# A change to a kernel

A Trainium2 kernel in raw Bass. Each change is traced through the code before it is run; then its result is given, and at the end why.

## The inputs

From the reference program:

~~~python
D_MODEL = 1024
BATCH = 1
SEQ = 256
DEPTH = 1
LRU_WIDTH = 512
LRU_BLOCKS = 8
LRU_BLOCK_DIM = LRU_WIDTH // LRU_BLOCKS
LRU_C = 8.0
CONV_WIDTH = 4
GDN_HEADS = 4
GDN_DK = 128
GDN_DV = 128
GDN_CHUNK = 64
SB_HEADS = 8
SB_DH = 64
SB_BLOCK = 128
GLA_HEADS = 4
GLA_DK = 128
GLA_DV = 128
GLA_GATE_RANK = 16
GLA_TAU = 16.0
GLA_CHUNK = 16
N_BRANCHES = 4
BRANCH_WIDTH = 512
N_EXPERTS = 16
N_GROUPS = 4
EXPERTS_PER_GROUP = N_EXPERTS // N_GROUPS
TOP_K = 2
D_EXPERT = 512
LN_EPS = 1e-5
NORM_EPS = 1e-6
DN_ALPHA = (2 * DEPTH) ** 0.25
DN_BETA = (8 * DEPTH) ** -0.25
IN_SPLITS = (
    LRU_WIDTH,
    3 * GDN_HEADS * GDN_DK,
    GDN_HEADS,
    GDN_HEADS,
    GDN_HEADS * GDN_DV,
    3 * SB_HEADS * SB_DH,
    GLA_HEADS * (2 * GLA_DK + GLA_DV),
    GLA_GATE_RANK,
    GLA_HEADS * GLA_DV,
    N_BRANCHES * D_MODEL,
)
D_IN = sum(IN_SPLITS)
_first_inputs = first_inputs
_narrow_inputs = first_inputs
DEPTH_2 = 2
N_MIXERS = 2
N_LAYERS_A = (DEPTH_2 + 1) // 2
def setup_inputs(seed=0):
    out = dict(first_inputs(seed))
    for name, value in second_inputs(seed + 1).items():
        if name != "x":
            out[name + "_2"] = value
    return out
def setup_inputs(seed=0):
    import zlib
    import numpy as np
    out = dict(_drawn_inputs(seed))
    spreads = {}
    factors = {'ada_b_2': 6.74,
     'pre_norm_2': 7.525,
     'post_norm_2': 8.0,
     'diff_lambda_2': 8.0,
     'diff_subln_2': 8.0}
    for name, (base, spread) in spreads.items():
        noise = np.random.default_rng([zlib.crc32(name.encode()), seed]).standard_normal(out[name].shape)
        drawn = base * np.exp(spread * noise) if base else spread * noise
        out[name] = __import__('jax').numpy.asarray(drawn.astype(out[name].dtype))
    for name, factor in factors.items():
        out[name] = (out[name] * factor).astype(out[name].dtype)
    return out
~~~

## The kernel

This version passes the check below. Parts that the changes do not touch are left out, as marked.

~~~python
import math
from collections import Counter
from contextlib import ExitStack
import numpy as np
import concourse.bass as bass
from concourse import mybir
F32 = mybir.dt.float32
I32 = mybir.dt.int32
F32R = mybir.dt.float32r
ALU = mybir.AluOpType
ACT = mybir.ActivationFunctionType
AX = mybir.AxisListType
S = 256
D = 1024
DT = D // 128
LRU, BRANCH, HEADS = 512, 512, 4
EXPERTS, D_EXPERT = 16, 512
GROUPS, IN_GROUP = 4, 4
TILES = S // 128 + GROUPS - 1
SLOTS = 128 * TILES
RUNS = TILES * IN_GROUP
# ... lines 22 to 30 left out
N_MOD = 9 * D
# ... lines 32 to 123 left out
def weight_loads(A):
# ... lines 125 to 134 left out
    def square(w):
        for r in range(0, D, 256):
# ... lines 137 to 145 left out
    for step, *which in STEPS:
# ... lines 147 to 149 left out
        elif step == "merge" or step == "merge_part" and which[1] == 0:
# ... lines 151 to 153 left out
            if d % 2 == 0:
                cols(w_in, C_MERGE + b * D + d * 128, 256)
# ... lines 156 to 163 left out
    marks = {"moe": len(out), "ada": ada_at, "proj": proj_at, "tail": tail_at}
    out += expert_units()
    for layer in range(2):
        for half in range(2):
            if half:
                mix = "dsa" if layer == 0 else "diff"
                first = marks["attention", layer] = len(out)
# ... lines 171 to 181 left out
            marks[layer, half] = len(out)
# ... lines 183 to 188 left out
    return out, marks
class Line:
    def __init__(self, eng, sem, own):
        self.eng, self.sem, self.own = eng, sem, own
# ... lines 193 to 201 left out
    def see(self, name, k=1):
        self.seen[name] += k
        self.eng.wait_ge(self.sem(name), self.seen[name])
    def mark(self, name, n=1):
        self.sent[name] += n
        self.eng.sem_inc(self.sem(name), n)
def build(nc, A, out):
    ctx = ExitStack()
    sems = {}
    def sem(name):
        if name not in sems:
            sems[name] = ctx.enter_context(nc.semaphore("s_" + name))
        return sems[name]
    def buf(name, *shape, dt=F32, ctx=ctx):
        return ctx.enter_context(nc.sbuf_tensor(name, list(shape), dt))
    loads, marks = weight_loads(A)
    moe = marks["moe"]
    split_no = {}
# ... lines 220 to 225 stand in the diff
    for first in (split_runs[0][0], split_runs[2][0]):
        k = split_no[first]
        split_no[first + 3], split_no[first + 4], split_no[first + 2] = k + 2, k + 3, k + 4
    lo_at = {n: 2 * (k + 1) for n, k in split_no.items()}
    def lo_wait(eng, n, r=0, back=0):
        eng.wait_ge(sem("w_lo"), r * 12 + (lo_at[n] - back))
    def is_wide(n):
        return any(a <= n < a + k and (n - a) % 3 < 2 for a, k in split_runs)
    mod = nc.dram_tensor("modulation", (2, N_MOD), F32, kind="Internal").ap()
    mod_raw = nc.dram_tensor("modulation_raw", (2, N_MOD), F32, kind="Internal").ap()
    def raw_rows(layer, q):
        n = 4 if q < 4 else 2
        return mod_raw[layer][q * 2048:q * 2048 + n * 512].rearrange("(j n) -> j n", n=512), 32 * n
    def quad_ends(layer, k):
        return sum(len(QUAD_UNITS[QUADS[l][j]]) for l, j in DRAINS[:DRAINS.index((layer, k)) + 1])
    with ctx:
        merged = buf("merged", 128, DT, S)
        m0 = ExitStack()
# ... lines 244 to 251 left out
        xs = buf("xs", 128, 2, D)
# ... lines 253 to 257 left out
        rowbc = buf("rowbc", 128, 4, D)
# ... lines 259 to 362 left out
        x_hi, x_lo = x_parts[:, 0, :, :], x_parts[:, 1, :, :]
# ... lines 364 to 373 left out
        own_no = buf("own_no", 128, TILES, ctx=m1)
# ... lines 375 to 377 left out
        to_token = buf("to_token", 128, TILES, S, dt=F32R, ctx=m1)
# ... lines 379 to 381 left out
        y_hi = buf("y_hi", 128, D, dt=F32R, ctx=m1)
        y_lo = buf("y_lo", 128, D, dt=F32R, ctx=m1)
# ... lines 384 to 396 left out
        first = marks["attention", 1]
# ... lines 398 to 403 left out
        h = buf("h", 128, 2, D, ctx=m2)
# ... lines 405 to 415 left out
        oT_d = proj[:, 0, 0:2048].rearrange("p (a b) -> p a b", b=S)
# ... lines 417 to 427 left out
        SUBLAYERS = ("ffn", "sparse", "ffn", "ffn", "differential", "ffn")
        LATE_DOWN = 0, 3
        SPARSE_WIDTHS = [256] * (A_IN // 256) + [A_IN % 256]
        ATTENTION_UNITS = {"sparse": -(-A_IN // 256) + ADA_UNITS - NEXT_ADA + D // 256, "differential": DIFF_IN // 256 + D // 256, "ffn": 0}
        def out_bank(n):
            return 0 if SUBLAYERS[n] == "differential" else 4
# ... lines 434 to 442 left out
        def _(sp):
# ... lines 444 to 446 left out
            for n in range(len(loads)):
# ... lines 448 to 451 left out
                else:
                    used = "wide_used" if is_wide(n) else "ada_used" if n in marks["ada"] else "unit_used"
# ... lines 454 to 460 left out
            for n, load in enumerate(loads):
                if n >= R:
                    sp.wait_ge(sem(after_unit[n - R][0]), after_unit[n - R][1])
                if n == moe:
                    sp.wait_ge(sem("tile_group"), 1)
                    group = [sp.value_load(tile_group[0:1, t:t + 1], min_val=0, max_val=GROUPS - 1) for t in range(TILES)]
# ... lines 467 to 477 left out
        def _(pool):
# ... lines 479 to 571 left out
            g.done(pool.iota(iota_i[:, 0:TILES], [[128, TILES]], 0, channel_multiplier=1))
            g.done(pool.tensor_copy(own_no[:, :], iota_i[:, 0:TILES]))
# ... lines 574 to 579 left out
            def mod_row(layer, k):
                return mod[layer][k * D:k * D + D]
            def load_pre(n):
                layer, sub = n // 3, n % 3
                if n:
                    pool.wait_ge(sem("xt_psum1"), 4 + 2 * n)
                else:
                    pool.wait_ge(sem("x_sorted"), 4 * TILES)
                load(pre_scale, mod_row(layer, 3 * sub + 1).partition_broadcast(128), "pre_here")
                load(pre_rows[:, 1, :], A["pre_norm_2"][layer][sub].partition_broadcast(128), "pre_here")
                g.see("pre_scaled")
                load(pre_shift, mod_row(layer, 3 * sub).partition_broadcast(1), "shift_here")
            load_pre(0)
            for n in range(6):
                layer, sub = n // 3, n % 3
                g.see("post_free")
                load(rowbc[:, 0, :], A["post_norm_2"][layer][sub].partition_broadcast(128), "post_here")
                load(rowbc[:, 1, :], mod_row(layer, 3 * sub + 2).partition_broadcast(128), "post_here")
# ... lines 598 to 606 left out
        def _(pe):
# ... lines 608 to 629 left out
            def turn_normed(n, i):
                if i == 0:
                    pe.wait_ge(sem("shift_here"), 16 * (n + 1))
                    if n == 0:
                        pe.wait_ge(sem("y_added"), 4 * TILES)
                for b in range(2):
                    for k in range(4):
                        c = (4 * b + k) * 128
                        mm(P[:, turn_bank(n) + 2 * i + b, k * 128:k * 128 + 128], pre_shift[:, c:c + 128], ones[0:1, :], start=k == 0, stop=False,
                           skip_group_check=True)
                t.see("turnable")
                for b in range(2):
                    for k in range(4):
                        c = (4 * b + k) * 128
                        x = mm(P[:, turn_bank(n) + 2 * i + b, k * 128:k * 128 + 128], h[:, i, c:c + 128], ident[:, :], start=False,
                               skip_group_check=True)
                    t.tell(x, "xt_psum%d" % b)
# ... lines 647 to 649 left out
            def square_out(lhs, name, turn_first, bank=4, ahead=lambda u: None, parts=None):
                def part(u, w, k, i):
                    for c in range(2):
                        o, q = P[:, bank + 2 * i + c, :], slice(c * 512, c * 512 + 512)
                        if parts:
                            x = mm3(o, lhs(2 * u + k, i), [p[:, k, q] for p in w], start=(u + k == 0), stop=(2 * u + k == 7))
                        else:
                            x = mm(o, lhs(2 * u + k, i), w[:, k, q], start=(u + k == 0), stop=(2 * u + k == 7))
                    return x
                def whole(u):
                    return take().rearrange("p (m n) -> p m n", n=D)
                unit_of = parts or whole
                for u in range(2):
                    ahead(u)
                    w = unit_of(u)
                    for k in range(2):
                        for i in range(2):
                            x = part(u, w, k, i)
                    t.tell(x, "unit_used")
                last = [unit_of(u) for u in (2, 3)] if parts is None else [None, None]
                for u in (2, 3):
                    ahead(u)
                    last[u - 2] = last[u - 2] or unit_of(u)
                    for k in range(2):
                        x = part(u, last[u - 2], k, 0)
                t.tell(x, name)
                for k in range(2):
                    x = part(2, last[0], k, 1)
                t.tell(x, "unit_used")
                part(3, last[1], 0, 1)
                turn_first()
                t.tell(part(3, last[1], 1, 1), name)
# ... lines 682 to 693 left out
            def split_unit(p, rows):
# ... lines 695 to 697 left out
                w = [part.rearrange("p (m n) -> p m n", n=256) for part in (wm_hi[:, p % 2, :], w_lo[:, n % R, :])]
                for k in range(2):
                    bank, r = proj_bank(), slice(k * 128, k * 128 + 128)
                    for d in range(DT):
                        if rows:
                            x = mm3(P[:, bank, 0:256], (xm_hi[:, d, r], xm_lo[:, d, r]), [part[:, d, :] for part in w],
                                    start=d == 0, stop=d == DT - 1)
                        else:
                            x = mm3(P[:, bank, 0:S], [part[:, d, r] for part in w], (xm_hi[:, d, :], xm_lo[:, d, :]),
# ... lines 707 to 909 left out
            def tail_weights(n, wide):
                lo_wait(pe, n)
                j = marks["tail"].index(n)
                return [w.rearrange("p (m n) -> p m n", n=wide) for w in (tail_hi[TAIL_PLACE[j]], w_lo[:, n % R, :])]
            def split_merge(bank, d, g, w):
                g = tail_weights(g, 256)
                for c in range(DT):
                    mm3(P[:, bank, 0:S], [part[:, c, (d % 2) * 128:(d % 2) * 128 + 128] for part in g], (xm_hi[:, c, :], xm_lo[:, c, :]),
# ... lines 918 to 921 left out
                for c in range(4):
                    x = mm3(P[:, bank, S:2 * S], [part[:, c, (d % 4) * 128:(d % 4) * 128 + 128] for part in w],
# ... lines 924 to 984 left out
            def first_mixer():
# ... lines 986 to 993 left out
                def out_rows(k, i):
                    if k == 1:
                        pe.wait_ge(sem("merged"), 4 * DT)
                    return [part[:, k, i * 128:i * 128 + 128] for part in (out_hi, out_lo)]
                square_out(out_rows, "mixer_out", lambda: turn_tile(0, "turnable"), ahead=lambda u: t.see("xm", 2), parts=lambda u: tail_weights(tail_unit(), D))
                fill_ada(5)
            def one_tile(o, i, w, arriving=False):
                r = slice(i * 128, i * 128 + 128)
                for d in range(DT):
                    if arriving and d % 4 == 0:
                        t.see("x_hi" if d else "x_hi0")
                    mm(o, x_hi[:, d, r], w[0][:, d, :], start=d == 0, stop=False)
                    mm(o, x_hi[:, d, r], w[1][:, d, :], start=False, stop=False)
                for d in range(DT):
                    if arriving and d % 4 == 0:
                        t.see("x_lo")
                    x = mm(o, x_lo[:, d, r], w[0][:, d, :], start=False, stop=d == DT - 1)
                return x
            def gate_up(f, w, gate, up, col, read):
                if read is not None:
                    pe.wait_ge(sem("hid"), read)
                for k, src in enumerate((gate, up)):
                    for d in range(DT):
                        x = mm3(P[0:w, f % 2, k * S:k * S + S], [part[:, d, col:col + w] for part in src],
                                (x_hi[:, d, :], x_lo[:, d, :]), start=d == 0, stop=d == DT - 1)
                return x
            def down(f, w, wd, row, ready, start, stop, tiles=(0, 1)):
                pe.wait_ge(sem("hid"), ready)
                for i in tiles:
                    for c in range(2):
                        x = mm3(P[:, 4 + 2 * i + c, :], [part[0:w, f, i * 128:i * 128 + 128] for part in (hid_hi, hid_lo)],
                                [part[0:w, row, c * 512:c * 512 + 512] for part in wd], start=start, stop=stop)
                return x
            def unit_at(n0, j, r, wide=256):
                lo_wait(pe, n0 + j, r)
                return [w[:, (n0 + j) % R, 0:(DT * wide if wide != D else UNIT)].rearrange("p (m n) -> p m n", n=wide)
                        for w in (w_hi, w_lo)]
            def first_tiles(n, n0, h0):
                wide = unit_at(n0, 0, 0), unit_at(n0, 1, 0)
                rows = 2 * (h0 // 22)
                for i in range(2):
                    if h0:
                        pe.wait_ge(sem("hid"), h0 + i - 1)
                    for k, src in enumerate(wide):
                        x = one_tile(P[:, i, k * S:k * S + S], i, src, arriving=k == 0)
                        if i + k == 0:
                            turn_normed(n, 1)
                    x.then_inc(sem("gu"), 1)
                wide = unit_at(n0, 3, 0), unit_at(n0, 4, 0)
# ... lines 1043 to 1050 left out
                wd = unit_at(n0, 2, 0, D)
                down(0, 128, wd, 0, h0 + 1, start=True, stop=False)
                down(1, 128, wd, 1, h0 + 2, start=False, stop=False).then_inc(sem("unit_used"), 1)
                down(2, 128, unit_at(n0, 5, 0, D), 0, h0 + 3, start=False, stop=False)
            def four_tiles(n0, r, h0):
                wide = [None, None]
                for f in range(4):
                    c = f // 2
                    if f % 2 == 0:
                        wide = unit_at(n0, 3 * c, r), unit_at(n0, 3 * c + 1, r)
                    gate_up(f, 128, wide[0], wide[1], (f % 2) * 128, r * 4 + (h0 + f - 1)).then_inc(sem("gu"), 1)
                    if f == 0:
                        wd = unit_at(n0 - R, 5, r, D)
# ... lines 1064 to 1066 left out
                    wd = unit_at(n0, 3 * (g // 2) + 2, r, D)
# ... lines 1068 to 1094 left out
            def slot_columns():
                t.see("sorting")
                for k in range(TILES):
# ... lines 1098 to 1107 left out
            def wide_half(name, s, half, bank):
                w = expert_unit(name, s, half)
                r = slice(s // IN_GROUP % 2 * 128, s // IN_GROUP % 2 * 128 + 128)
                for m in range(4):
                    c = 4 * half + m
                    x = mm3(P[:, bank, :], (x_hi[:, c, r], x_lo[:, c, r]), [part[:, m, :] for part in w],
# ... lines 1114 to 1124 left out
            def down_half(s, half):
# ... lines 1126 to 1128 left out
                for m in range(2):
                    j = 2 * half + m
                    for c in range(2):
                        x = mm3(P[:, 5 + c, :], (hid_hi[:, j, r], hid_lo[:, j, r]), [part[:, 2 * m + c, :] for part in w],
# ... lines 1133 to 1139 left out
            def experts():
# ... lines 1141 to 1154 left out
                for s in range(RUNS + 1):
                    k, e = s // IN_GROUP, s % IN_GROUP
                    gathering = e == 2 and k + 1 < TILES
                    scattering = e == 1 and 0 < k
                    if e == 3 and k + 1 < TILES:
# ... lines 1160 to 1162 left out
                    if s < RUNS:
# ... lines 1164 to 1177 left out
                        if scattering:
                            pe.wait_ge(sem("y_split"), k)
# ... lines 1180 to 1197 left out
                    if s:
                        pe.wait_ge(sem("run_hT"), s)
                        if (s - 1) % IN_GROUP == 0 and s > 1:
                            pe.wait_ge(sem("y_split"), (s - 1) // IN_GROUP)
# ... lines 1202 to 1206 left out
                pe.wait_ge(sem("y_split"), TILES)
                for b in range(4):
                    scatter(TILES - 1, b, b)
                unit[0] += len(expert_at)
            tiles_before = [0]
            def ffn(n):
# ... lines 1213 to 1217 left out
                wide = unit_at(m, 0, 0), unit_at(m, 1, 0)
                gate_up(0, 128, wide[0], wide[1], 0, k0 - 1).then_inc(sem("gu"), 1)
                gate_up(1, 128, wide[0], wide[1], 128, k0).then_inc(sem("gu"), 1)
                held, last = unit_at(m - R, 5, 0, D), unit_at(m, 2, 0, D)
# ... lines 1222 to 1229 left out
            def turns(pieces):
                for k in range(0, len(pieces), 4):
# ... lines 1232 to 1234 left out
                    part = pieces[k:k + 4]
                    for m, src in enumerate(part):
                        x = pe.transpose(P[:, 2 + q % 2, m * 128:m * 128 + 128], src, ident[:, :])
                    t.tell(x, "turn")
            def project(sub, widths, woven={}):
                places = PROJ_PLACES[SUBLAYERS[sub]]
                for n, (u, i) in enumerate(project_order(len(widths))):
                    w, width = unit_at(unit[0], places[u], 0), widths[u]
# ... lines 1243 to 1245 left out
                    if n == 0:
                        turn_normed(sub, 1)
# ... lines 1248 to 1250 left out
            def sparse(sub):
                project(sub, SPARSE_WIDTHS, WOVEN)
# ... lines 1253 to 1281 left out
                units = [(i, hg) for i in range(2) for hg in range(4)]
                def scores(n):
                    i, hg = units[n]
# ... lines 1285 to 1290 left out
                    for k in range(4):
                        hh = 4 * hg + k
# ... lines 1293 to 1298 left out
                for n, (i, hg) in enumerate(units):
# ... lines 1300 to 1320 left out
                square_out(lambda k, i: oT[:, k, i * 128:i * 128 + 128], "out", lambda: turn_normed(sub + 1, 0))
            dup2 = big[:, 0, :].rearrange("p (a b) -> p a b", b=128)
            def differential(sub):
                n0 = unit[0]
                project(sub, [256] * 8)
                values_from = t.sent["proj"]
                def values(n):
                    i, u = n // 4, n % 4
                    pe.wait_ge(sem("proj_out"), values_from + n)
                    w = unit_at(n0, 8 + u, 0)
# ... lines 1331 to 1336 left out
                units = [(i, hg) for i in range(2) for hg in range(4)]
                base_s = t.sent["s_psum"]
                def scores(n):
                    i, hg = units[n]
# ... lines 1341 to 1345 left out
                    for k in range(4):
                        hh, c = 2 * hg + k // 2, k % 2
# ... lines 1348 to 1352 left out
                def head_sums(hg, bank):
                    t.see("squares")
                    t.tell(mm(P[:, bank, :], ones[:, :], sq_o[:, hg * 512:hg * 512 + 512]), "square_sums")
                scores(0)
                scores(1)
                for n, (i, hg) in enumerate(units):
# ... lines 1359 to 1366 left out
                            head_sums(k, k)
                        head_sums(2, 3)
                    t.see("p_ready")
                    for k in range(2):
                        for j in range(i + 1):
                            x = pe.transpose(P[:, 2, (2 * k + j) * 128:(2 * k + j) * 128 + 128],
                                             pr_d[:, k, j * 128:j * 128 + 128], ident[:, :])
                    t.tell(x, "pt")
                    pe.wait_ge(sem("pt_out"), t.sent["pt"])
                    pe.wait_ge(sem("proj_out"), values_from + n + 1)
                    for k in range(2):
                        hh = 2 * hg + k
                        for j in range(i + 1):
                            x = mm(P[:, 4 + hh // 2, (hh % 2) * S + i * 128:(hh % 2) * S + i * 128 + 128],
                                   proj[:, j, 2048 + hh * 128:2048 + hh * 128 + 128], pT_d[:, 2 * k + j, :],
                                   start=j == 0, stop=j == i)
                    t.tell(x, "o_psum")
                unit[0] += 4
# ... lines 1385 to 1392 stand in the diff
            for n, kind in enumerate(SUBLAYERS):
                if n == 0 or SUBLAYERS[n - 1] == "ffn":
                    turn_normed(n, 0)
                {"ffn": ffn, "sparse": sparse, "differential": differential}[kind](n)
        @block.scalar
        def _(act):
            a = Line(act, sem, "act")
            def f(o, i, fn, name=None, **kw):
                a.done(act.activation(o, i, fn, **kw), name)
            def rsqrt(o, i, scale, eps, name=None):
                f(o, i, ACT.Ln, scale=scale, bias=eps)
                f(o, o, ACT.Exp, name, scale=-0.5)
            def take_xT(sub=None):
                a.see("xt_psum1", 2)
                bank = 4 if sub else 6
                for c in range(4, 8):
                    name = "xt_act" if c == 7 else None
                    src = P[:, bank:bank + 2, (c - 4) * 128:(c - 3) * 128]
                    dst = xT[:, c, :].rearrange("p (i s) -> p i s", i=2)
                    if sub is None:
                        f(dst, src, ACT.Copy, name)
                    else:
                        f(dst, src, ACT.Identity, name, scale=cols[:, V_LN_G + c:V_LN_G + c + 1], bias=cols[:, V_LN_B + c:V_LN_B + c + 1])
            def columns(n, i):
                a.see("xt_psum1")
                f(x_hi[:, 4:8, i * 128:i * 128 + 128], P[:, turn_bank(n) + 1 + 2 * i, :].rearrange("p (c s) -> p c s", s=128), ACT.Copy, "x_hi")
            def high(n0, js, r=0):
                for j in js:
                    if n0 + j in split_no:
                        slot, half = (n0 + j) % R, UNIT // 2
                        act.wait_ge(sem("unit%d" % slot), r * 16 + 16 * ((n0 + j) // R + 1))
                        for c in (0, half):
                            act.activation(w_hi[:, slot, c:c + half], ring[:, slot, c:c + half],
                                           ACT.Copy).then_inc(sem("w_hi"), 1)
            def out_tile(dst, fn=ACT.Copy, scale=1.0, width=S, used=None):
# ... lines 1428 to 1437 left out
            def a_cols():
# ... lines 1439 to 1441 left out
                f(wsm_parts[:, 0, :, 0:32].rearrange("p d (e n) -> p d e n", e=2), wsm[:, :, 8:24].unsqueeze(2).to_broadcast([128, DT, 2, 16]), ACT.Copy)
                f(wsm_parts[:, 0, :, 32:40], wsm[:, :, 0:8], ACT.Copy, "xm_hi")
            def ada_drain(layer, k):
# ... lines 1445 to 1449 left out
                f(ada_row[0:p, :], P[0:p, BANKS[layer][k], :], ACT.Copy, "ada_out")
# ... lines 1451 to 1458 left out
            def a_small():
                a.see("small_psum")
                f(lrT[:, :], P[0:16, 3, 0:S], ACT.Copy)
                f(tmpm[32:40, :], P[32:40, 3, 0:S], ACT.Copy, "beta_rows")
# ... lines 1463 to 1469 left out
            def high_proj(p):
                n = marks["proj"][p]
                act.wait_ge(sem("unit%d" % (n % R)), 16 * (n // R + 1))
                for c in (0, UNIT // 2):
                    act.activation(wm_hi[:, p % 2, c:c + UNIT // 2], ring[:, n % R, c:c + UNIT // 2], ACT.Copy).then_inc(sem("w_hi"), 1)
# ... lines 1475 to 1517 left out
            def a_c_z(hp):
# ... lines 1519 to 1522 left out
                f(c_zs[:, hp % 2, :, :], P[:, 2:4, 0:384], ACT.Copy, "c_act")
# ... lines 1524 to 1529 left out
            def a_c_out(hp):
                a.see("c_o")
                f(yT[2][:, hp, :], P[:, 6, 0:S], ACT.Copy, "y2")
# ... lines 1533 to 1554 left out
            def a_b_nat():
                a.see("b_nat")
                f(b_X[:, :, :], P[:, 6:8, :], ACT.Copy, "branch_act")
            def a_b_y(lv, half):
                a.see("b_Yp")
                f(b_Y[:, 4 * half:4 * half + 4, :], P[:, 2 + half, :].rearrange("p (h s) -> p h s", s=128), ACT.Copy, "b_Y")
            def a_b_uw():
                a.see("b_uw")
                f(b_u[:, :, :], P[:, 2:4, :], ACT.Copy)
                f(b_wT[:, :, :], P[:, 4:6, :], ACT.Copy, "branch_act")
# ... lines 1565 to 1574 left out
            def a_tail_hi(j):
                n, hi = marks["tail"][j], tail_hi[TAIL_PLACE[j]]
                act.wait_ge(sem("unit%d" % (n % R)), 16 * (n // R + 1))
                for c in (0, UNIT // 2):
                    act.activation(hi[:, c:c + UNIT // 2], ring[:, n % R, c:c + UNIT // 2], ACT.Copy).then_inc(sem("w_hi"), 1)
            def a_y_parts():
                act.wait_ge(sem("y1"), 1)
                f(y_parts[:, 0, :, :], yT[1][:, :, :], ACT.Copy, "xm_hi")
            def a_out_parts(d):
                act.wait_ge(sem("merged"), TAIL + d + 1)
                f(out_hi[:, d, :], merged[:, d, :], ACT.Copy, "xm_hi")
# ... lines 1586 to 1599 left out
            def silus(n0, tiles=range(4), r=0, h0=0, after=AFTER):
                for k in tiles:
# ... lines 1602 to 1607 left out
                    high(n0, after[k], r)
            tiles, unit = [0], [moe]
            def high_at(n):
                act.wait_ge(sem("unit%d" % (n % R)), 16 * (n // R + 1))
                for c in (0, UNIT // 2):
                    act.activation(w_hi[:, n % R, c:c + UNIT // 2], ring[:, n % R, c:c + UNIT // 2], ACT.Copy).then_inc(sem("w_hi"), 1)
            def sorted_rows(k, q, bank):
                a.see("x_sorted")
                r = slice(k % 2 * 128, k % 2 * 128 + 128)
                f(x_parts[:, :, 2 * q:2 * q + 2, r], P[:, bank, :].rearrange("p (h c s) -> p h c s", h=2, s=128), ACT.Copy, "x_taken")
            def y_high(k):
# ... lines 1619 to 1621 left out
                for c in range(2):
                    f(y_hi[:, c * 512:c * 512 + 512], P[:, 5 + c, :], ACT.Copy, "run_hi")
            def a_experts():
# ... lines 1625 to 1629 left out
                for i in range(2):
                    f(rows_hi[:, i, :, :], xs[:, i, :].rearrange("p (f c) -> p c f", c=DT), ACT.Copy, "rows_hi")
# ... lines 1632 to 1638 left out
                for s in range(RUNS + 1):
                    k, e = s // IN_GROUP, s % IN_GROUP
                    gathering = e == 2 and k + 1 < TILES
                    if s:
# ... lines 1643 to 1648 left out
                        f(hid_hi[:, :, r], P[:, 4, :].rearrange("p (j s) -> p j s", s=128), ACT.Copy, "run_hi")
# ... lines 1650 to 1675 left out
                high(unit[0], (0, 1))
                y_high(TILES - 1)
# ... lines 1678 to 1684 left out
            def row_squares(i):
                a.see("row")
                f(acc[:, i, :], xs[:, i, :], ACT.Square, accum_out=st[:, 8 + i:9 + i])
                f(st[:, 8 + i:9 + i], st[:, 8 + i:9 + i], ACT.Sqrt, "row_rs", scale=1 / D, bias=eps_ln[:, 1:2])
            def out_squares(n, i):
# ... lines 1690 to 1693 left out
                f(acc[:, i, 0:512], P[:, out_bank(n) + 2 * i, :], ACT.Square, "row_rs", accum_out=one)
                f(one, one, ACT.Identity, scale=1 / D, bias=eps_ln[:, 1:2])
                a.see("row")
                f(acc[:, i, 512:D], P[:, out_bank(n) + 1 + 2 * i, :], ACT.Square, accum_out=two)
                f(st[:, 16 + i:17 + i], two, ACT.Sqrt, "row_rs", scale=1 / D, bias=one)
# ... lines 1699 to 1716 left out
            def project_out(sub, k):
                widths = project_widths[SUBLAYERS[sub]]
                u, i = project_order(len(widths))[k]
                out_tile(proj[:, i, u * 256:u * 256 + widths[u]], width=widths[u], used=k in (2, 3) or k > 4 and k % 2 == 1)
            def a_ffn(n):
# ... lines 1722 to 1725 left out
                f(hid_hi[:, 0:2, :].rearrange("p a b -> p (a b)"), P[:, 2, :], ACT.Copy, "hid_first")
# ... lines 1727 to 1732 left out
            def turned(dsts):
                for dst in dsts:
# ... lines 1735 to 1737 left out
                    f(dst, P[:, 2 + k % 2, 0:n * 128].rearrange("p (a b) -> p a b", b=128), ACT.Copy, "turned")
# ... lines 1739 to 1744 left out
            def a_project(sub):
                units = len(project_widths[SUBLAYERS[sub]])
                places = PROJ_PLACES[SUBLAYERS[sub]]
                ahead = 2 if SUBLAYERS[sub] == "sparse" else 3
                high(unit[0], (places[2],))
                for k in range(2 * units):
                    if ahead == 3 and k % 2 == 0:
                        high(unit[0], (places[k // 2 + 3],))
                    if k:
                        project_out(sub, k)
                    if ahead == 2 and k % 2 == 0 and 3 <= k // 2 + 2 < units:
                        high(unit[0], (places[k // 2 + 2],))
            def a_sparse(n):
# ... lines 1758 to 1777 left out
                softmax_exps(0, 0, bigs)
                for n in range(8):
                    i, hg = n // 4, n % 4
                    if n < 7:
                        softmax_exps(n + 1, (n + 1) // 4, bigs)
                    if n in (2, 4):
                        ada_drain(1, 1 + n // 2)
                    for j in range(i + 1):
                        a.see("pt")
                        f(pT[:, j, :, :], P[:, 2 + a.sent["pt_out"] % 2, :].rearrange("p (a b) -> p a b", b=128), ACT.Copy, "pt_out")
                    a.see("o_psum")
                    f(oT[:, 2 * hg:2 * hg + 2, i * 128:i * 128 + 128],
                      P[:, 4 + n % 2, 0:S].rearrange("p (a b) -> p a b", b=128), ACT.Copy, "o_out")
                ada_drain(1, 4)
                high(unit[0] + ATTENTION_UNITS["sparse"], range(3))
            def values_out(n):
                i, u = n // 4, n % 4
                a.see("proj")
                f(proj[:, i, 2048 + u * 256:2304 + u * 256], P[:, 3 if n else 7, 0:256], ACT.Copy, "proj_out")
                if i:
                    a.mark("unit_used")
            def a_differential(n):
                a_project(n)
                values_out(0)
                high(unit[0], (11,))
                a.see("lam_in")
                f(st[:, 56:58], st[:, 56:58], ACT.Exp, "lam_exp")
                for i in range(2):
                    r = slice(i * 128, i * 128 + 128)
                    turned([qT_d[:, 0:4, r], qT_d[:, 4:8, r], kT_d[:, 0:4, r], kT_d[:, 4:8, r]])
                def head_roots(hg, fn):
                    o = sq_o[:, hg * 512:hg * 512 + 512]
                    if fn == ACT.Ln:
                        a.see("square_sums")
                        bank = (0, 1, 3, 4)[hg]
                        f(o, P[:, bank, :], ACT.Ln, scale=1 / 128, bias=eps_ln[:, 1:2])
                    else:
                        f(o, o, ACT.Exp, "o_rs", scale=-0.5)
                softmax_exps(0, 0, bigs_d)
                for n in range(8):
                    i, hg = n // 4, n % 4
                    if n < 7:
                        softmax_exps(n + 1, (n + 1) // 4, bigs_d)
                        values_out(n + 1)
                    else:
                        for k in range(3):
                            head_roots(k, ACT.Ln)
                    a.see("pt")
                    src = P[:, 2, :].rearrange("p (k j b) -> p k j b", k=2, j=2)
                    f(pT_d.rearrange("p (k j) b -> p k j b", j=2)[:, :, 0:i + 1, :], src[:, :, 0:i + 1, :], ACT.Copy, "pt_out")
                    if n == 7:
                        for k in range(3):
                            head_roots(k, ACT.Exp)
# ... lines 1831 to 1838 stand in the diff
            take_xT()
            f(xm_hi[:, 4:8, :], xT[:, 4:8, :], ACT.Copy, "xm_hi")
            for step, *which in STEPS:
                if step in act_steps:
                    act_steps[step](*which)
            layer_norm_rs(2)
            a_experts()
            for n, kind in enumerate(SUBLAYERS):
                {"ffn": a_ffn, "sparse": a_sparse, "differential": a_differential}[kind](n)
                unit[0] += ATTENTION_UNITS[kind]
                turnover(n, kind)
        @block.vector
        def _(dve):
            v = Line(dve, sem, "dve")
            def tt(o, x, y, op, name=None):
                v.done(dve.tensor_tensor(o, x, y, op), name)
            def ts(o, x, s1, s2=None, op0=ALU.mult, op1=None, name=None):
                v.done(dve.tensor_scalar(o, x, s1, s2, op0, op1) if s2 is not None else
# ... lines 1857 to 1867 left out
            def take_xT(sub=None):
                v.see("xt_psum0", 2)
                bank = 2 if sub else 4
                for c in range(4):
# ... lines 1872 to 1874 left out
                    if sub is None:
# ... lines 1876 to 1878 left out
            def columns(n, i):
# ... lines 1880 to 1882 left out
                copy(x_hi[:, 0:4, r], p[0], "x_hi0")
                tt(x_lo[:, 0:4, r], p[0], x_hi[:, 0:4, r].bitcast(F32), ALU.subtract, "x_lo")
                v.see("x_hi")
                tt(x_lo[:, 4:8, r], p[1], x_hi[:, 4:8, r].bitcast(F32), ALU.subtract, "x_lo")
            def low(n0, js, r=0):
                for j in js:
                    n = n0 + j
                    if n in split_no:
                        slot, half = n % R, UNIT // 2
                        for q, c in enumerate((0, half)):
                            dve.wait_ge(sem("w_hi"), r * 12 + (2 * split_no[n] + q + 1))
                            dve.tensor_tensor(w_lo[:, slot, c:c + half], ring[:, slot, c:c + half],
                                              w_hi[:, slot, c:c + half].bitcast(F32), ALU.subtract).then_inc(sem("w_lo"), 1)
            def rope_angles():
# ... lines 1897 to 1909 left out
                for c in range(2):
# ... lines 1911 to 1913 left out
                    ts(k, k, magic, None, ALU.subtract)
# ... lines 1915 to 1920 left out
            def v_cols():
# ... lines 1922 to 1925 left out
                tt(lo, wsm[:, :, 8:24].unsqueeze(2).to_broadcast([128, DT, 2, 16]), hi.bitcast(F32), ALU.subtract)
                tt(wsm_parts[:, 1, :, 32:40], wsm[:, :, 0:8], wsm_parts[:, 0, :, 32:40].bitcast(F32), ALU.subtract, "xm")
# ... lines 1928 to 1957 left out
            def low_proj(p):
                n = marks["proj"][p]
                for q, c in enumerate((0, UNIT // 2)):
                    dve.wait_ge(sem("w_hi"), 2 * split_no[n] + q + 1)
                    dve.tensor_tensor(w_lo[:, n % R, c:c + UNIT // 2], ring[:, n % R, c:c + UNIT // 2],
                                      wm_hi[:, p % 2, c:c + UNIT // 2].bitcast(F32), ALU.subtract).then_inc(sem("w_lo"), 1)
# ... lines 1964 to 2010 left out
            def v_d_gate():
# ... lines 2012 to 2023 left out
                tt(d_kd[:, :, :].rearrange("p h (c k) -> p (h c) k", k=16), B4[:, :, 15:16].to_broadcast([128, 64, 16]), B4, ALU.subtract, "branch_dve")
# ... lines 2025 to 2060 left out
            def v_b_decay():
# ... lines 2062 to 2066 left out
                tt(b_dm[:, :, :], P[:, 2:4, :].rearrange("p i (h s) -> p (i h) s", s=128), along(small[:, 72:80], 128), ALU.subtract)
                ts(b_dm[:, :, :], b_dm[:, :, :], 0.0, None, ALU.min, name="b_dif")
                tt(small[:, 80:88], small[:, 80:88], small[:, 72:80], ALU.subtract, "b_st")
# ... lines 2070 to 2074 left out
            def v_b_kk():
# ... lines 2076 to 2079 left out
                tt(b_XT[:, :, :], over(ident[:, :], 8), b_XT[:, :, :], ALU.subtract, "b_dve")
# ... lines 2081 to 2099 left out
            def v_b_xy(lv, half):
                u = slice(4 * half, 4 * half + 4)
                v.see("b_XY")
                if lv < 5:
                    tt(b_X[:, u, :], b_X[:, u, :], P[:, 4 + half, :].rearrange("p (h s) -> p h s", s=128), ALU.subtract, "b_dve")
                tt(b_XT[:, u, :], b_XT[:, u, :], P[:, 6 + half, :].rearrange("p (h s) -> p h s", s=128), ALU.subtract,
# ... lines 2106 to 2111 left out
            def v_b_w(c):
# ... lines 2113 to 2118 left out
                tt(b_vn[r, :, :], b_u[r, 4 * i:4 * i + 4, :], P[r, 2, :].rearrange("p (h s) -> p h s", s=128), ALU.subtract, "b_dve")
# ... lines 2120 to 2148 left out
            def v_tail_lo(j):
                n, hi = marks["tail"][j], tail_hi[TAIL_PLACE[j]]
                for q, c in enumerate((0, UNIT // 2)):
                    dve.wait_ge(sem("w_hi"), 2 * split_no[n] + q + 1)
                    dve.tensor_tensor(w_lo[:, n % R, c:c + UNIT // 2], ring[:, n % R, c:c + UNIT // 2],
                                      hi[:, c:c + UNIT // 2].bitcast(F32), ALU.subtract).then_inc(sem("w_lo"), 1)
            def v_y_parts():
                v.see("xm_hi")
                tt(y_parts[:, 1, :, :], yT[1][:, :, :], y_parts[:, 0, :, :].bitcast(F32), ALU.subtract, "xm")
            def v_out_parts(d):
                v.see("xm_hi")
                tt(out_lo[:, d, :], merged[:, d, :], out_hi[:, d, :].bitcast(F32), ALU.subtract, "xm")
# ... lines 2161 to 2174 left out
            def row_scale(i, src, name=None):
                v.see("row_rs")
                recip(st[:, 4 + i:5 + i], st[:, 4 + i:5 + i])
                ts(xs[:, i, :], src[:, i, :], st[:, 2 * i:2 * i + 1], st[:, 4 + i:5 + i], ALU.subtract, ALU.mult, name)
            def route():
# ... lines 2180 to 2212 left out
                past = srt[:, 28:28 + 4 * TILES].rearrange("p (k g) -> p k g", g=4)
                tt(past, along(slot_no[:, 0:TILES], 4), over(ends, TILES), ALU.is_ge)
                v.done(dve.tensor_reduce(srt[:, 48:48 + TILES], past, AX.X, ALU.add))
                ts(srt[:, 48:48 + TILES], srt[:, 48:48 + TILES], float(GROUPS - 1), None, ALU.min)
                copy(tile_group[:, 0:TILES], srt[:, 48:48 + TILES], "tile_group")
                tt(base, ends, c, ALU.subtract)
# ... lines 2219 to 2225 left out
                for i in range(2):
                    tt(rows_lo[:, i, :, :], xs[:, i, :].rearrange("p (f c) -> p c f", c=DT), rows_hi[:, i, :, :].bitcast(F32), ALU.subtract,
# ... lines 2228 to 2240 left out
            def hidden(k, r, h0, done=0):
                n = 2 * (h0 + k)
                for part in (hid_hi, hid_lo) if done else ():
                    ts(part[0:done, k, :], ones256[0:done, :], 0.0)
# ... lines 2245 to 2250 left out
                dve.tensor_tensor(hid_lo[done:128, k, :], x, hi.bitcast(F32), ALU.subtract).then_inc(sem("hid"), 1)
# ... lines 2252 to 2254 left out
            def low_at(n):
                for q, c in enumerate((0, UNIT // 2)):
                    dve.wait_ge(sem("w_hi"), 2 * split_no[n] + q + 1)
                    dve.tensor_tensor(w_lo[:, n % R, c:c + UNIT // 2], ring[:, n % R, c:c + UNIT // 2],
                                      w_hi[:, n % R, c:c + UNIT // 2].bitcast(F32), ALU.subtract).then_inc(sem("w_lo"), 1)
            def y_low(k):
                v.see("run_hi", 2)
                for c in range(2):
                    tt(y_lo[:, c * 512:c * 512 + 512], P[:, 5 + c, :], y_hi[:, c * 512:c * 512 + 512].bitcast(F32), ALU.subtract,
                       "y_split" if c else None)
# ... lines 2265 to 2269 left out
            def v_experts():
# ... lines 2271 to 2284 left out
                for k in range(TILES):
                    ts(to_token[:, k, :], P[:, 4, 0:S], own_no[:, k:k + 1], None, ALU.is_equal,
                       name="slots_read" if k == TILES - 1 else None)
                for s in range(RUNS + 1):
                    k, e = s // IN_GROUP, s % IN_GROUP
                    scattering = e == 1 and 0 < k < TILES
                    if s:
                        if scattering:
                            y_low(k - 1)
                        v.see("run_hi")
                        r = slice((s - 1) % 2 * 128, (s - 1) % 2 * 128 + 128)
                        tt(hid_lo[:, :, r], P[:, 4, :].rearrange("p (j s) -> p j s", s=128), hid_hi[:, :, r].bitcast(F32),
                           ALU.subtract, "run_hT")
# ... lines 2298 to 2331 left out
                low(unit[0], (0, 1))
                y_low(TILES - 1)
# ... lines 2334 to 2358 left out
            def out_rows(n, i):
                v.see("out")
                tt(h[:, i, 512:D], P[:, out_bank(n) + 1 + 2 * i, :], rowbc[:, 1, 512:D], ALU.mult, "row")
                v.see("row_rs")
                tt(h[:, i, 0:512], P[:, out_bank(n) + 2 * i, :], rowbc[:, 1, 0:512], ALU.mult)
# ... lines 2364 to 2387 left out
            def v_ffn(n):
                h0, n0 = tiles[0], unit[0]
                for i in range(2):
                    dve.wait_ge(sem("silu"), h0 + i + 1)
                    tt(hid[:, i, :], silu[:, i, :], P[:, i, S:2 * S], ALU.mult, "hid_rows")
                    low(n0, FIRST_AFTER[n in LATE_DOWN][i])
                v.see("hid_first")
                dve.sem_inc(sem("hid_part"), 4)
                dve.tensor_tensor(hid_lo[:, 0:2, :].rearrange("p a b -> p (a b)"), P[:, 2, :],
                                  hid_hi[:, 0:2, :].rearrange("p a b -> p (a b)").bitcast(F32), ALU.subtract).then_inc(sem("hid"), 2)
                for k in (2, 3):
                    hidden(k, 0, h0)
                    low(n0, AFTER[k])
# ... lines 2401 to 2403 left out
                with dve.Fori(0, 4) as r:
                    for k in range(4):
                        hidden(k, r, h0 + 4)
                        low(n0 + 6, AFTER[k], r)
                if n < 5:
                    in_gain(n + 1)
                for k in range(2):
                    hidden(k, 0, h0 + 20, 0 if k else FF_DONE)
                    low(n0 + 30, LAST_AFTER[k])
                tiles[0] += 22
                unit[0] += 3 * FF_GROUPS
            def apply_rope(i, c0, heads):
# ... lines 2416 to 2423 left out
                tt(x1, w[0], w[1], ALU.subtract)
# ... lines 2425 to 2458 left out
            def v_sparse(sub):
                low(unit[0], PROJ_PLACES["sparse"][2:])
# ... lines 2461 to 2474 left out
                out_gain(sub, "sparse")
                in_gain(sub + 1)
# ... lines 2477 to 2494 left out
                for n in range(8):
                    i, hg = n // 4, n % 4
# ... lines 2497 to 2508 left out
                low(unit[0] + ATTENTION_UNITS["sparse"], range(3))
# ... lines 2510 to 2512 left out
            def v_differential(sub):
                low(unit[0], range(2, 10))
# ... lines 2515 to 2518 left out
                low(unit[0], (10, 11))
# ... lines 2520 to 2524 left out
                tt(st[:, 58:59], st[:, 56:57], st[:, 57:58], ALU.subtract)
                ts(st[:, 58:59], st[:, 58:59], LAM_INIT, None, ALU.add)
                out_gain(sub, "differential")
                in_gain(sub + 1)
                v.done(dve.memset(hid[:, 0, 0:128], 0.0))
                copy(hid[:, 0, 128:256], causal_neg[:, :])
                ts(st[:, 59:60], cols[:, V_SUB:V_SUB + 1], 1.0 - LAM_INIT)
                mask = hid[:, 0, 128:256], hid[:, 0, :]
                masked_rows(0, 0, mask[0], bigs_d)
                for n in range(8):
                    i, hg = n // 4, n % 4
                    kw = 128 * (i + 1)
                    if n < 7:
                        masked_rows(n + 1, (n + 1) // 4, mask[(n + 1) // 4], bigs_d)
                    big_n, c = row_parts(n, bigs_d)
                    ts(st[:, c + 1:c + 4:2], st[:, c + 1:c + 4:2], st[:, 58:59])
                    for k in range(2):
                        ts(big_n[:, 2 * k + 1, 0:kw], big_n[:, 2 * k + 1, 0:kw], st[:, c + 1 + 2 * k:c + 2 + 2 * k])
                    if n >= 1:
                        dve.wait_ge(sem("pt"), pt_count(8) + n)
# ... lines 2545 to 2554 stand in the diff
            copy(xm_hi[:, 0:4, :], xT[:, 0:4, :])
            tt(xm_lo[:, 0:4, :], xT[:, 0:4, :], xm_hi[:, 0:4, :].bitcast(F32), ALU.subtract)
            v.see("xm_hi")
            tt(xm_lo[:, 4:8, :], xT[:, 4:8, :], xm_hi[:, 4:8, :].bitcast(F32), ALU.subtract, "xm")
            for step, *which in STEPS:
                if step in dve_steps:
                    dve_steps[step](*which)
            for i in range(2):
                v.see("mixer_out")
                if i:
                    v.mark("unit_used")
                else:
                    dve.wait_ge(sem("ln_here"), 80)
                stt(xs[:, i, :], xs[:, i, :], 2 * DN_ALPHA, two_banks(4 + 2 * i), ALU.mult, ALU.add)
                row_stats(i, xs)
                row_scale(i, xs, "turnable")
            dve.wait_ge(sem("ln_here"), 80)
# ... lines 2572 to 2577 left out
def kernel(**inputs):
# ... lines 2579 to 2586 left out
    out = nc.dram_tensor("out", (1, S, D), F32, kind="ExternalOutput").ap()
    build(nc, aps, out)
    return run_bass_kernel_spmd(nc, [arrays], core_ids=[0]).results[0]["out"]
~~~

## The check

Each version is built for the chip and then run in the instruction-level simulator with its race detector on. The run must end, and the outputs must be finite and agree with the reference within bounds. A version can fail by a data race, a semaphore race, a deadlock, NaN or inf, wrong values, a read of memory that it has not written, or a refusal by the build. The simulator fills memory that was never written with NaN and refuses most reads of bytes that still belong to an earlier tile. The race detector takes semaphore waits and drains, with what follows from them, as order. Queue order serves between TensorE's matmuls and transposes, except in the row-tile case below; on another engine it does not order a compute instruction's write after an earlier compute instruction's read, whatever the distance. It also counts as data races, when nothing orders them, two engines on one PSUM bank and 32-partition quadrant, reads included; two matmuls from different row tiles of one tiling mode into one bank and quadrant; and two Pool instructions in which different Q7 cores both read or both write the same 16 partitions, the cores being counted from each operand's start partition. A wait on an engine's compute instruction covers its earlier compute instructions. Most reads of SBUF or PSUM bytes last written under another tensor's name are refused, padding included.

## Change 1, to the kernel above

~~~diff
--- before.py
+++ after.py
@@ -220,6 +220,7 @@
     expert_at = {u: moe + k for k, u in enumerate(expert_units())}
     split_runs = [(marks[l, h], 3 * FF_GROUPS) for l in range(2) for h in range(2)]
     attention_units = {marks["attention", l] + k for l, kind in enumerate(("sparse", "differential")) for k in PROJ_PLACES[kind]}
+    attention_units |= {marks["attention", 1] + 12 + k for k in range(4)}
     for n in range(len(loads)):
         if n in marks["proj"][WHOLE:] or n in marks["tail"] or n in attention_units or any(a <= n < a + k for a, k in [(moe, len(expert_at))] + split_runs):
             split_no[n] = len(split_no)
@@ -1385,8 +1386,13 @@
                 def ahead(u):
                     if u == 1:
                         head_sums(3, 4)
-                    t.see("o_normed")
-                square_out(lambda k, i: oT_d[:, k, i * 128:i * 128 + 128], "out", lambda: turn_normed(sub + 1, 0), out_bank(sub), ahead)
+                    pe.wait_ge(sem("y_split"), TILES + u + 1)
+                def out_unit(u):
+                    w = unit_at(unit[0], 0, 0, D)
+                    unit[0] += 1
+                    return w
+                square_out(lambda k, i: [part[:, k, i * 128:i * 128 + 128] for part in (x_hi, x_lo)], "out", lambda: turn_normed(sub + 1, 0),
+                           out_bank(sub), ahead, out_unit)
             t.see("consts")
             first_mixer()
             experts()
@@ -1831,8 +1837,16 @@
                     a.see("o_psum")
                     if i:
                         f(sq_o[:, hg * 512:hg * 512 + 512], P[:, 4 + hg, :], ACT.Square, "squares")
+                    if n == 6:
+                        high(unit[0], (12,))
                 head_roots(3, ACT.Ln)
                 head_roots(3, ACT.Exp)
+                for hg in range(4):
+                    a.see("o_normed")
+                    f(x_hi[:, 2 * hg:2 * hg + 2, :], oT_d[:, 2 * hg:2 * hg + 2, :], ACT.Copy, "run_hi")
+                    if hg == 1:
+                        high(unit[0], (13,))
+                high(unit[0], (14, 15))
                 high(unit[0] + ATTENTION_UNITS["differential"], range(3))
             a.see("consts")
             table(ACT.Copy)
@@ -2545,10 +2559,20 @@
                     for k in range(2):
                         stt(pr_d[:, k, 0:kw], big_n[:, 2 * k, 0:kw], st[:, c + 2 * k:c + 2 * k + 1], big_n[:, 2 * k + 1, 0:kw],
                             ALU.mult, ALU.subtract, "p_ready" if k else None)
-                for hg in range(4):
+                low(unit[0], (12,))
+                def normed(hg):
                     v.see("o_rs")
                     stt(oT_d[:, 2 * hg:2 * hg + 2, :].rearrange("p a b -> p (a b)"), sq_o[:, hg * 512:hg * 512 + 512], st[:, 59:60],
                         P[:, 4 + hg, :], ALU.mult, ALU.mult, "o_normed")
+                normed(0)
+                for hg in range(4):
+                    if hg < 3:
+                        normed(hg + 1)
+                    v.see("run_hi")
+                    tt(x_lo[:, 2 * hg:2 * hg + 2, :], oT_d[:, 2 * hg:2 * hg + 2, :], x_hi[:, 2 * hg:2 * hg + 2, :].bitcast(F32), ALU.subtract, "y_split")
+                    if hg == 1:
+                        low(unit[0], (13,))
+                low(unit[0], (14, 15))
                 low(unit[0] + ATTENTION_UNITS["differential"], range(3))
             v.see("consts")
             take_xT()
~~~

### Trace

1. The hunks, in order.
 - Build: `attention_units` gains `marks["attention", 1] + 12 + k`, k = 0..3. The differential sublayer's four output units get a `split_no`, which shifts the later `w_hi`/`w_lo` counts.
 - PE: `ahead(u)` now waits `y_split` ≥ `TILES + u + 1` where it saw `o_normed`. `out_unit` fetches `(w_hi, w_lo)` pairs, and the left operand becomes `(x_hi, x_lo)`. Output banks stay 0..3, because `out_bank` gives 0 for differential.
 - ACT: `high(unit[0], (12,))` at n == 6. After `head_roots(3, ...)`, a loop over hg sees `o_normed`, copies `oT_d` to `x_hi` and tells `run_hi`; `high` of 13 sits inside it, and 14, 15 follow it.
 - DVE: `low` of 12, a `normed` function run one head group ahead, `run_hi` seen, `x_lo` written and `y_split` told; `low` of 13, 14 and 15.

2. Numbering of the split units. `DIFF_IN // 256 + D // 256` covers 12 projection units and 4 output units: the values use `unit_at(n0, 8 + u, 0)`, u = 0..3, so the outputs are 12..15. `split_no[n] = len(split_no)` is given in rising n. ACT converts places 3..10 in `a_project`, then 11, then 12 at n == 6, 13 in the new loop, 14 and 15, then the next sublayer's `range(3)`. DVE takes `range(2, 10)`, (10, 11), 12, 13, (14, 15), `range(3)`. Both orders match the numbering. The override for `split_runs[0]` and `split_runs[2]` only permutes inside those runs. The shift is consistent.

3. Unit indices on PE. `project` leaves `unit[0]` eight further on, as the printed `unit[0] += 4` for the values and `8 + u` from `n0` suggest, so `unit[0]` is n0 + 12 when `square_out` starts. Each `out_unit` reads `unit_at(unit[0], 0, 0, D)` and adds one: units 12, 13, 14, 15. ACT's and DVE's `unit[0]` stays at the base until `ATTENTION_UNITS[kind]` is added, so 12..15 name the same units there. With `wide == D` the view is `0:UNIT`, m by 1024, which fits `p[:, k, q]`, q a 512-column slice.

4. Could `high` of 12 overwrite a `w_hi` slot still being read? With the R = 6 that the `r * 12` step implies, unit 12 shares a slot with unit 6. `high` waits for the load of unit 12, and sp waits on `after_unit[n - R]` before that load. The counts in `after_unit` are in left-out lines. By the printed marks, the projection units are marked in `project_out` and values units 8..11 by `values_out`, n = 4..7. Units 12 and 13 need 6 and 7 released; 14 and 15 need 8 and 9. All those marks precede the tail of `a_differential`, so nothing printed blocks these loads.

5. Operands. `x_hi` and `x_lo` are indexed `[:, c, 0:256]` with c up to 7 elsewhere, so `[:, 2*hg:2*hg+2, :]` fits `oT_d`'s 256-column groups. The copies are SBUF to SBUF on ACT and the subtraction is SBUF to SBUF on DVE, which the `columns` code also uses. `mm3` takes pairs on both sides. No illegal operand is visible.

6. Values already on the reused semaphores. `y_low` tells `y_split` once per call (`"y_split" if c else None`). Its calls are `y_low(k - 1)` for k = 1..4 and `y_low(TILES - 1)`. With TILES = 256 // 128 + 3 = 5, that is 5 increments, and PE waits for exactly `TILES` at the end of `experts`. So `ahead(0)` waits for 6 and `ahead(1)` for 7; the 6th comes only from the new DVE loop at hg = 0.
 For `run_hi`, ACT tells 20 from `hid_hi` (s = 1..20) and two from each of 5 `y_high` calls, 30 in all on the printed lines. DVE sees 20 and 5 × 2, also 30. The new `v.see("run_hi")` at hg = 0 therefore waits for the 31st, which is ACT's `x_hi` copy for hg = 0.

7. Is the order on ACT compatible with that? After the n loop ACT runs:
 `head_roots(3, ACT.Ln)`
 `head_roots(3, ACT.Exp)`
 `for hg in range(4): a.see("o_normed"); f(x_hi..., "run_hi")`.
 The Ln branch begins with `a.see("square_sums")`. The n == 7 branch already took three (`for k in range(3): head_roots(k, ACT.Ln)`), so this one waits for the fourth. Skill page "PSUM" puts ScalarE's queue as strict FIFO, and a wait in that stream holds the following instructions, so no `x_hi` copy starts before the fourth `square_sums`.

8. Who gives the fourth `square_sums`? Only `head_sums` tells it. The weave in the unit loop gives `head_sums(k, k)` and `head_sums(2, 3)`; ACT's bank tuple `(0, 1, 3, 4)` puts groups 0, 1, 2 there, and group 3 in bank 4. `head_sums(3, 4)` stands in `ahead` under `if u == 1`. `square_out` runs `for u in range(2): ahead(u); w = unit_of(u); ...`, so `ahead(0)` precedes `ahead(1)` in the PE stream.

9. First trip of `square_out` by hand. `ahead(0)`: u is 0, so no `head_sums`; `pe.wait_ge(sem("y_split"), 6)`. PE stands there until DVE writes `x_lo` for hg = 0. DVE after the n loop: `low(12)`, `normed(0)` (o_rs 1 exists), then hg = 0: `normed(1)` (o_rs 2 exists), `v.see("run_hi")` for 31. ACT stands in `head_roots(3, ACT.Ln)` for `square_sums` 4.
 So PE waits for DVE's `y_split` 6, DVE waits for ACT's `run_hi` 31, and ACT waits for PE's `square_sums` 4, which PE would issue only after its present wait. Each increment lies behind another engine's blocked wait: a closed ring.

10. Can a count open the ring? In the old form, `ahead(0)` saw the first `o_normed`, which needed only `o_rs` 1 from ACT's n == 7 work, so PE went on to `head_sums(3, 4)`. The new condition adds ACT's split copy between them, and that copy is queued behind group 3's roots. An extra increment of `run_hi` or `y_split` in left-out lines could open it, but the printed counts of 30 and 5 balance with their waits, and PE's `wait_ge(sem("y_split"), TILES)` agrees.

11. Remaining places. `head_sums(3, 4)` writes bank 4, which `normed(0)` reads; the `y_split` 6 wait would follow `normed(0)` on DVE, so that order would hold. Bank 4 + 3 is read by `normed(3)`, and the output banks 0..3 are disjoint from banks 4..7. The roots read banks 0, 1 and 3, and DVE's `o_rs` waits put those reads before the `y_split` that would admit the output matmuls of group 0 and 1 for the first two banks; bank 3's read for group 2 precedes ACT's later work. No race is seen before the stop.

12. Weighing. The numbering, indices, slots and operands close. The ring of step 9 is met on every schedule, since each engine's own program order fixes it and no data race was found earlier. The forecast is a hang at the start of the differential sublayer's output projection.

Verdict before the run: it deadlocks (chance of passing: 3 in 100).

### Result

The version deadlocked.

~~~text
DeadlockException: Deadlock detected!
simulate(): machine quiescent with 9 timeline(s) still parked — deadlock:
  Core 0: DVE waits for ACT, ACT waits for PE, PE waits for DVE.
  The program has branches, so an instruction said to be still to come may never run.
  Core 0: DVE is stuck at I-16677 (TensorTensor, kernel.py:1868): s_run_hi (Sem244) is 30 and must be >= 31. ACT I-13084 (Activation, kernel.py:1407) would add 1, but comes 4 instructions after I-13079, where ACT is stuck; 3 more instructions would add to it.
  Core 0: ACT is stuck at I-13079 (Activation, kernel.py:1407): s_square_sums (Sem161) is 6 and must be >= 7. PE I-9894 (Matmult, kernel.py:618) would add 1, but comes 25 instructions after I-9868, where PE is stuck.
  Core 0: PE is stuck at I-9868 (EventSemaphore, just before kernel.py:618): s_y_split (Sem200) is 5 and must be >= 6. DVE I-16677 (TensorTensor, kernel.py:1868) would add 1, but DVE is stuck at it; 3 more instructions would add to it.
  Core 0: SP is stuck at I-999 (DMACopy, kernel.py:472): s_unit_used (Sem108) is 108 and must be >= 109. ACT I-13134 (EventSemaphore, just before kernel.py:1407) would add 1, but comes 37 instructions after I-13079, where ACT is stuck; 8 more instructions would add to it.
  Core 0: PL is stuck at I-1311 (DMACopy, kernel.py:485): s_post_free (Sem142) is
~~~

## Trying a fix

Step 9 found this ring: `s_run_hi` 30 of 31, `s_square_sums` 6 of 7 and `s_y_split` 5 of 6 are its three waits. `head_sums(3, 4)` must precede PE's first `y_split` wait, yet still follow `normed(0)`, which reads bank 4.

~~~diff
--- before.py
+++ after.py
@@ -1385,5 +1385,6 @@
                 unit[0] += 4
                 def ahead(u):
-                    if u == 1:
+                    if u == 0:
+                        t.see("o_normed")
                         head_sums(3, 4)
                     pe.wait_ge(sem("y_split"), TILES + u + 1)
~~~

The first `o_normed` needs only `o_rs` 1, unit 12's split and DVE's earlier work, none of them behind the fourth `square_sums`. PE can then feed ACT's roots, and the `run_hi` and `y_split` chain runs. Bank 4 stays ordered after `normed(0)`. Remaining risks are left-out aliases of `x_hi` and `x_lo` and the ring's load counts; the printed orders close, so passing is likely. Chance of passing: 85 in 100.

The patched version passed the check.

The pass confirms that the ring is gone and that no fault hid behind it; the patched version was not run on a chip. The patch cures the fault and keeps every part of the change. It only makes unit 0's output matmuls follow group 3's sums. The cause's "must precede PE's first `y_split` wait" is too strong: moving ACT's early copies ahead of `head_roots(3, ACT.Ln)` is another place to break the ring.

## Why change 1 failed

The deciding rule is that each engine's stream holds what follows a blocked wait. Before the change `ahead(0)` needed only the first `o_normed`, which rested on roots that ACT had already finished at n == 7, with no ACT copy between. Skill page "Debugging Trainium Hangs" names an unsatisfiable set of waits as a cause of hangs, so a chip would hang too.

The trace in hindsight. The forecast was right. Step 9 decided it, and step 6's counts of 30 and 5 hold.

Step 8 is false in "Only `head_sums` tells it". The reported `square_sums` is 6 before the missing one, while the trace's three `head_sums` calls account for 3. The other three likely come from lines not printed. The sum is still the fourth of this sublayer, so the ring stands.

Step 5 is false in naming `columns` as a precedent for SBUF to SBUF copies: its ACT copy reads `P`, which is PSUM. The `xm_hi` copy from `xT` is a nearer one, and the operands are still legal. Step 2 leaves out place 2, which `high(unit[0], (places[2],))` converts before places 3 to 10; the two orders still match.

Step 10's doubt, an extra increment in left-out lines, is settled by the printed values. Steps 3 and 4 rested partly on left-out lines (the unit advance in `project`, and `after_unit`). The patched version keeps the same unit fetches and passed.

To carry over. When a change makes one engine's wait depend on a new copy on a second engine, list what that second engine must wait for before the copy in program order, and check that the first engine does not issue any of it after the new wait.
